# A change to a kernel

A Trainium2 kernel in raw Bass. Each change is traced through the code before it is run; then its result is given, and at the end why.

## The inputs

From the reference program:

~~~python
D_MODEL = 1024
BATCH = 1
SEQ = 512
DEPTH = 1
MIX_WIDTH = D_MODEL
ATTN_WIDTH = D_MODEL // 2
GDN_WIDTH = MIX_WIDTH - ATTN_WIDTH
DIFF_HEAD_DIM = 128
DIFF_QK_DIM = DIFF_HEAD_DIM // 2
DIFF_HEADS = ATTN_WIDTH // DIFF_HEAD_DIM
ATTN_BLOCK = 128
GDN_HEAD_DIM = 128
GDN_HEADS = GDN_WIDTH // GDN_HEAD_DIM
CONV_WIDTH = 4
GDN_CHUNK = 64
IN_COLS = 3 * ATTN_WIDTH + 4 * GDN_WIDTH + 2 * GDN_HEADS
N_KEYS = 128
N_EXPERTS = N_KEYS * N_KEYS
PEER_HEADS = 8
PEER_TOPK = 16
PEER_KEY_DIM = 256
PEER_HALF = PEER_KEY_DIM // 2
PEER_BLOCK = 128
MOD_CHUNKS = 6
NORM_EPS = 1e-6
NEG_INF = -1e30
kernel_name = "hymba_diffattn_gdn_peer_layer"
_drawn_inputs = setup_inputs
def setup_inputs(seed: int = 0) -> dict:
    key = jax.random.key(seed)
    ks = jax.random.split(key, 24)
    D = D_MODEL
    def nrm(k, shape, scale):
        return jax.random.normal(k, shape, jnp.float32) * scale
    dt = jnp.exp(jax.random.uniform(ks[10], (DEPTH, GDN_HEADS), jnp.float32,
                                    minval=math.log(1e-3), maxval=math.log(1e-1)))
    return {
        "x": nrm(ks[0], (BATCH, SEQ, D), 1.0),
        "c": nrm(ks[1], (BATCH, D), 1.0),
        "w_mod": nrm(ks[2], (DEPTH, D, MOD_CHUNKS * D), 0.5 * D ** -0.5),
        "b_mod": nrm(ks[3], (DEPTH, MOD_CHUNKS * D), 0.01),
        "pre_mix_gain": 1.0 + nrm(ks[4], (DEPTH, D), 0.02),
        "post_mix_gain": 1.0 + nrm(ks[5], (DEPTH, D), 0.02),
        "pre_ffn_gain": 1.0 + nrm(ks[6], (DEPTH, D), 0.02),
        "post_ffn_gain": 1.0 + nrm(ks[7], (DEPTH, D), 0.02),
        "w_in": nrm(ks[8], (DEPTH, D, IN_COLS), D ** -0.5),
        "conv_w": nrm(ks[9], (DEPTH, CONV_WIDTH, 3 * GDN_WIDTH), CONV_WIDTH ** -0.5),
        "a_log": jnp.log(jax.random.uniform(ks[11], (DEPTH, GDN_HEADS), jnp.float32,
                                             minval=1.0, maxval=16.0)),
        "dt_bias": dt + jnp.log(-jnp.expm1(-dt)),
        "lambda_q1": nrm(ks[12], (DEPTH, DIFF_QK_DIM), 0.1),
        "lambda_k1": nrm(ks[13], (DEPTH, DIFF_QK_DIM), 0.1),
        "lambda_q2": nrm(ks[14], (DEPTH, DIFF_QK_DIM), 0.1),
        "lambda_k2": nrm(ks[15], (DEPTH, DIFF_QK_DIM), 0.1),
        "attn_norm_gain": 1.0 + nrm(ks[16], (DEPTH, DIFF_HEAD_DIM), 0.02),
        "gdn_norm_gain": 1.0 + nrm(ks[17], (DEPTH, GDN_HEAD_DIM), 0.02),
        "w_out": nrm(ks[18], (DEPTH, MIX_WIDTH, D), MIX_WIDTH ** -0.5),
        "w_query": nrm(ks[19], (DEPTH, D, PEER_HEADS * PEER_KEY_DIM), D ** -0.5),
        "sub_keys": nrm(ks[20], (DEPTH, PEER_HEADS, 2, N_KEYS, PEER_HALF), PEER_HALF ** -0.5),
        "expert_down": nrm(ks[21], (DEPTH, N_EXPERTS, D), D ** -0.5),
        "expert_up": nrm(ks[22], (DEPTH, N_EXPERTS, D), D ** -0.5),
    }
def setup_inputs(seed=0):
    import zlib
    import numpy as np
    out = dict(_drawn_inputs(seed))
    spreads = {}
    factors = {'post_ffn_gain': 8.0, 'lambda_q2': 4.591, 'gdn_norm_gain': 3.018}
    for name, (base, spread) in spreads.items():
        noise = np.random.default_rng([zlib.crc32(name.encode()), seed]).standard_normal(out[name].shape)
        drawn = base * np.exp(spread * noise) if base else spread * noise
        out[name] = __import__('jax').numpy.asarray(drawn.astype(out[name].dtype))
    for name, factor in factors.items():
        out[name] = (out[name] * factor).astype(out[name].dtype)
    return out
~~~

## The kernel

This version passes the check below. Parts that the changes do not touch are left out, as marked.

~~~python
import math
from contextlib import ExitStack
import concourse.bass as bass
from concourse import mybir
F32 = mybir.dt.float32
F32R = mybir.dt.float32r
BF16 = mybir.dt.bfloat16
I32 = mybir.dt.int32
U32 = mybir.dt.uint32
ALU = mybir.AluOpType
ACT = mybir.ActivationFunctionType
AX_X = mybir.AxisListType.X
P = 128
D = 1024
SEQ = 512
KD = D // P
NB = SEQ // P
H = 4
HD = 128
QK = 64
CH = 128
NCH = SEQ // CH
CJ = 64
EPS = 1e-6
NEG = -1e30
LOG_FLOOR = -1e4
LOWEST = -3.4e38
LAMBDA_INIT = 0.8 - 0.6 * math.exp(0.0)
PH = 8
TOPK = 16
N_TILES = 128
T_KQ, T_GDN, T_Z, T_OUT, T_QUERY = 8, 12, 24, 28, 36
SLOT0 = T_KQ + 1
N_MOD = 48
T_DOWN = 52
T_UP = T_DOWN + N_TILES
T_ALL = T_UP + N_TILES
RAW = 4
SPLIT = 2
AHEAD = RAW + 2
WSLOT = 4
BEST = (3, 25, 57, 89)
NG = NB - 1
TD = NG * P
ROWS = 8
PICKS = PH * TOPK
APICK = 8
MGROUP = 16
DOWN_BANK = (6, 7, 4, 5)
GATE_TILE = 116
GATE_BANK = (4, 0)
CELLS = N_TILES * P * TD
# ... lines 53 to 59 stand in the diff
WARM = 11
WARM_QUERY = 6
FINISH = (3, 0, 1, 2)
def mod_order(m):
    half, r = divmod(m, 24)
    return (3 * half + r % 2, r // 2) if r < 16 else (3 * half + 2, r - 16)
def build(nc, x, c, mod_tiles, mod_bias_col, gain_cols, in_tiles,
          ba_w, conv_col, a_log, dt_bias, lambdas, head_gain_cols, out_tiles, query_tiles, keys_t,
          expert_tiles, out):
    act_dram = nc.dram_tensor("act_scratch", (N_TILES, P, SEQ), F32).ap()
    gate_flat = nc.dram_tensor("gate_scratch", (CELLS + NG * P * PICKS,), F32).ap()
    gate_dram = gate_flat[0:CELLS].rearrange("(n p t) -> n p t", n=N_TILES, p=P)
    block_l = nc.dram_tensor("block_l_scratch", (P, 256), F32).ap()
    block_t = nc.dram_tensor("block_t_scratch", (P, 512), F32).ap()
    x1_dram = nc.dram_tensor("x1_scratch", (NB, P, D), F32).ap()
    with ExitStack() as ctx:
        def sem(name):
            return ctx.enter_context(nc.semaphore(name))
        cursor = [17408]
        def at(name, shape, dt, offset=None):
            size = 2 if dt == BF16 else 4
            for n in shape[1:]:
                size *= n
            offset = cursor[0] if offset is None else offset
            cursor[0] = offset + (size + 31) // 32 * 32
            assert cursor[0] <= 229344, (name, cursor[0])
            return nc.alloc_sbuf_tensor_at(name, shape, dt, offset=offset)
        ident = at("ident", [P, P], F32)
        acol = at("acol", [P, 2, KD], F32)
        bcol = at("bcol", [P, 2, KD], F32)
        gaincol = at("gaincol", [P, 4, KD], F32)
        modbcol = at("modbcol", [P, 6, KD], F32)
        small = at("small", [P, 64], F32)
        iota16 = at("iota16", [P, TOPK], BF16)
        iotaN = at("iotaN", [P, P], F32)
        gate_m_at = cursor[0]
        gate_m = at("gate_m", [P, D], F32)
        gate_f = at("gate_f", [P, D], F32)
        raw = at("raw", [P, RAW, D], F32)
        whi = at("whi", [P, SPLIT, D], F32R)
        wlo = at("wlo", [P, SPLIT, D], F32R)
        acts = cursor[0]
        act_hi = at("act_hi", [P, KD, SEQ], F32R)
        act_lo = at("act_lo", [P, KD, SEQ], F32R)
        phase = cursor[0]
        xn = at("xn", [P, NB, D], F32)
        LT = at("LT", [P, NB, 512], F32, phase)
        kdec = at("kdec", [P, NB, 512], F32)
        LMA = at("LMA", [P, NB, H * CJ], F32, cursor[0] - 2 * 512 * 4)
        modx = at("modx", [P, 4, D], F32, phase)
        l2r = at("l2r", [P, 8, SEQ], F32, phase)
        modr = at("modr", [P, 8, D], F32)
        cursor[0] -= 4 * D * 4
        onat = at("onat", [P, NB, D], F32, cursor[0] - 4 * D * 4)
        xs2 = at("xs2", [P, NB, D], F32, cursor[0] - 4 * D * 4)
        kq = cursor[0]
        kaT = at("kaT", [P, H, SEQ], F32)
        qaT = at("qaT", [P, H, SEQ], F32)
        osq = at("osq", [P, NB * D], F32, kq)
# ... lines 119 to 178 left out
        def mask4(m):
            return masks[:, m, :].unsqueeze(1).to_broadcast([P, H, P])
# ... lines 181 to 219 left out
        bank = [ctx.enter_context(nc.psum_tensor(f"bank{i}", [P, 512], F32)) for i in range(8)]
        cursor[0] = phase
        S = at("S", [P, NB, 2 * PH, P], F32)
# ... lines 223 to 245 left out
        idx_cell = at("idx_cell", [P, NG, P], U32)
        merged = at("merged", [P, NG, P], F32)
# ... lines 248 to 334 left out
        s_lt = sem("L_scaled_then_block_inverses")
        s_blk = sem("blocks_moved")
        s_zt = sem("unit_blocks_then_zeroed_T")
        s_vt = sem("gdn_vk_transposed")
        s_vtd = sem("gdn_qk_and_vk_scaled")
        s_lm = sem("inv_masked")
        s_pp = sem("inv_P")
        s_pc = sem("inv_P_copied")
        s_tt = sem("inv_update")
        s_td = sem("inv_T_ready")
        s_uw = sem("gdn_uw")
        s_uwc = sem("gdn_uw_copied")
        s_qg = sem("q_decayed")
        s_car = sem("scan_state_decayed")
        s_osq = sem("gdn_head_squares")
        s_asq = sem("attn_head_squares_then_roots")
        s_ona = sem("attn_heads_normed")
        s_wS = sem("scan_wS")
        s_vn = sem("scan_vnew")
        s_kv = sem("scan_kv")
        s_qkv = sem("scan_outputs")
        s_st = sem("scan_state")
        s_oc = sem("scan_out_copied")
        s_oms = sem("head_mean_squares")
        s_omr = sem("head_roots")
        s_on = sem("heads_normed")
        s_oT = sem("o_transposed")
        s_ohi = sem("o_hi")
        s_olo = sem("o_lo")
        s_xr = sem("x_again_landed")
        s_rx = sem("x1_inverse_root")
        s_yg = sem("y_gated")
        s_x1 = [sem(f"x1_ready{b}") for b in range(NB)]
        s_x1o = sem("x1_stored")
        s_key = sem("keys_landed")
        s_qT = sem("query_copied")
        s_qs = sem("key_scores")
        s_S = sem("key_scores_copied")
        s_act = sem("gelu_done")
        s_ast = [sem(f"act_stored{i}") for i in range(2)]
        s_best = sem("topk_best")
        s_gexp = sem("topk_exp")
        s_zm = sem("zeros_made")
        s_zst = sem("gate_cells_zeroed")
        s_mrg = sem("merged_gates_ready")
        s_sct = [sem(f"gate_groups_scattered{i}") for i in range(2)]
        s_ain, AIN0 = s_modl[0:4], 16 * 6
        s_gin, GIN0 = s_modl[4:8], 16 * 6
        s_cf = sem("coef_ready")
        s_chi = sem("coef_hi")
        s_clo = sem("coef_lo")
        s_x1l = sem("x1_landed")
        s_idx = sem("sparse_picks_ready")
        s_asp = [sem(f"picked_acts_landed{i}") for i in range(2)]
        s_csp = sem("picked_coefs_ready")
        s_rowl = [sem(f"picked_row_pair_landed{i}") for i in range(ROWS // 2)]
        s_axpy = sem("picked_row_added")
        s_yb = sem("y_block_done")
# ... lines 393 to 399 stand in the diff
        def mod_slot(m):
            if m < 16:
                t = modr[:, m % 8, :]
            elif 36 <= m < 40:
                home = zs[:] if m < 38 else qkvT[:, 8:12, :]
                t = home.rearrange("p (a b) n -> p a (b n)", a=2)[:, m % 2, :]
            elif m < 40:
                t = modx[:, m % 4, :] if m % 8 < 4 else modr[:, m % 4, :]
            else:
                t = modf[:, m % 8, :]
            return t, s_modl[m % 8], 16 * (m // 8 + 1)
        def raw_wait(eng, n):
            eng.wait_ge(s_raw[n % RAW], 16 * (n // RAW + 1))
        l_flat = LT[:].rearrange("p t (h n) -> p (t h) n", h=H)
        t_flat = Tm[:].rearrange("p t (h n) -> p (t h) n", h=H)
        l_cells = block_l.rearrange("(b g) (k m) -> b k g m", b=8, k=16)
        t_cells = block_t[:, 0:256].rearrange("(b g) (m n) -> b m g n", b=8, m=16)
        tt_flat = TT[:].rearrange("p t (h n) -> p (t h) n", h=H)
        tt_cells = block_t[:, 256:512].rearrange("(b g) (c m) -> b c g m", b=8, c=16)
        block = ctx.enter_context(nc.Block())
        @block.sync
        def _(sp):
            dq = sp.dma_start
            dq(c_row[0:1, :], c.unsqueeze(0)).then_inc(s_crow, 16)
            for b in range(NB):
                dq(xn[:, b, :], x[b]).then_inc(s_x[b], 16)
            for dst, src in [(gaincol[:], gain_cols), (modbcol[:], mod_bias_col), (baw[:], ba_w)]:
                dq(dst, src).then_inc(s_c, 16)
            def load_mod(m):
                if m == 16:
                    sp.wait_ge(s_xT, KD)
                if 8 <= m < 40:
                    sp.wait_ge(s_modu, m - 7)
                dst, landed, _ = mod_slot(m)
                dq(dst, mod_tiles[m]).then_inc(landed, 16)
            def load_raw(n, src, form=None):
                if n >= RAW:
                    sp.wait_ge(s_lo, n - RAW + 1)
                dst = raw[:, n % RAW, :]
                if form is not None:
                    dst = dst.rearrange(form, c=H)
                dq(dst, src).then_inc(s_raw[n % RAW], 16)
            first_kq = in_tiles[8:8 + H].rearrange("c p (q j) -> p c q j", q=4)
            for m in range(16):
                load_mod(m)
                if m % 4 == 3:
                    for n in (m // 2 - 1, m // 2):
                        if n % 2 == 0:
                            load_raw(n, in_tiles[n // 2])
                        else:
                            load_raw(n, first_kq[:, :, n // 2, :], "p (c j) -> p c j")
            for dst, src in [(mrow[:, 0:48], conv_col),
                             (hgain, head_gain_cols),
                             (alog4, a_log.partition_broadcast(P)),
                             (dt4, dt_bias.partition_broadcast(P)),
                             (lam_in, lambdas.partition_broadcast(P))]:
                dq(dst, src).then_inc(s_hc, 16)
            gate_cells = gate_flat[0:CELLS].rearrange("(p q) -> p q", p=P)
            for n in range(T_KQ, T_OUT):
# ... lines 459 to 470 left out
                for q in range(max(2 * (n - FILL_FROM), 0), min(2 * (n - FILL_FROM) + 2, FILLS)):
                    dq(gate_cells[:, q * NB * SEQ:(q + 1) * NB * SEQ],
                       zeros[:].rearrange("p t n -> p (t n)")).then_inc(s_zst, 16)
# ... lines 474 to 510 left out
            def down_tiles(t0, count):
                with sp.Fori(0, count // 4) as i:
                    for j in range(4):
                        t = i * 4 + (t0 + j)
                        sp.wait_ge(s_act, t + 1)
# ... lines 516 to 526 left out
            sp.wait_ge(s_idx, 1)
            for r in range(2):
                sp.wait_ge(s_sct[r], 8 * PICKS * NG)
# ... lines 530 to 565 left out
        def _(pool):
# ... lines 567 to 592 left out
                return ap.rearrange("p (h n) -> p h n", h=H)
            pool.wait_ge(s_lo, T_KQ)
            lo(T_KQ, T_KQ)
            pool.wait_ge(s_lo, SLOT0 + 1)
            lo(SLOT0 + 1, SLOT0 + 1)
            pool.wait_ge(s_baT, 1)
            g.memset(zeros[:], 0.0).then_inc(s_zm, 1)
            lo(SLOT0 + 2, SLOT0 + 2)
            lows(SLOT0 + 3, T_Z)
            pool.wait_ge(s_mx, 13)
            g.memset(tblk[:], 0.0)
            g.drain()
            g.memset(tblk[:].rearrange("p m n -> p (m n)")[:, 0:256:17], 1.0).then_inc(s_zt, 1)
            for n in range(T_Z, T_OUT):
                pool.wait_ge(s_hi, n + 1)
                g.tensor_tensor(wlo[:, n % SPLIT, :].rearrange("p (k m) -> p k m", k=KD),
                                z_natural[:, :, (n - T_Z) * P:(n - T_Z + 1) * P],
                                whi[:, n % SPLIT, :].bitcast(F32).rearrange("p (k m) -> p k m", k=KD),
                                ALU.subtract).then_inc(s_lo, 1)
            pool.wait_ge(s_pt, H * NB)
            g.memset(Tm[:], 0.0)
            pool.wait_ge(s_av, H * NB)
            g.memset(TT[:], 0.0)
            g.memset(PM[:, :, 0:H * CJ], 0.0).then_inc(s_zt, 1)
            pool.wait_ge(s_lt, NB + 1)
            for n in range(T_OUT, T_OUT + 2):
                lo(n, n)
            for t in range(NB):
                pool.wait_ge(s_tm, t + 1)
                g.tensor_copy(odd_T(t).rearrange("p (q b) -> p q b", b=32),
                              side(Tm[:, t, :], 4, 1)).then_inc(s_od, 1)
            pool.wait_ge(s_kg, 2 * NB)
            pool.wait_ge(s_ce, NB)
            for b in range(NB):
                q = qkvT[:, 0:H, b * P:(b + 1) * P]
                last = g.tensor_tensor(q, q, by_head(egT[:, b, :]), ALU.mult)
            last.then_inc(s_qg, 1)
            pool.wait_ge(s_uw, NB)
            for c in range(NCH - 1):
                pool.wait_ge(s_st, c + 1)
                g.tensor_tensor(by_head(carried), by_head(state[:]),
                                g_last[:, 4 * c:4 * c + 4].unsqueeze(2).to_broadcast([P, H, P]),
                                ALU.mult).then_inc(s_car, 1)
            for n in range(T_OUT + 2, T_QUERY):
                pool.wait_ge(s_hi, n + 1)
                h, l = out_weights(n)
                g.tensor_tensor(l[:], raw[:, n % RAW, :].rearrange("p (a n) -> p a n", a=2),
                                h[:].bitcast(F32), ALU.subtract).then_inc(s_lo, 1)
            for n in range(2):
                pool.wait_ge(s_hi, T_QUERY + n + 1)
                g.tensor_tensor(wlo4[:, 2 + n, :], raw[:, (T_QUERY + n) % RAW, :],
                                whi4[:, 2 + n, :].bitcast(F32), ALU.subtract).then_inc(s_lo, 1)
            for n in range(T_QUERY + 2, T_QUERY + 4):
                lo(n, n)
            lows(T_QUERY + 4, T_DOWN)
            for n in range(T_DOWN, T_DOWN + POOL_DOWN):
                pool.wait_ge(s_hi, n + 1)
                g.tensor_tensor(wlo4[:, n % WSLOT, :], raw[:, n % RAW, :],
# ... lines 651 to 673 stand in the diff
                for k in range(q * APICK, (q + 1) * APICK):
                    g.indirect_dma_start(
                        out=asp[:, k:k + 1], out_offset=None, in_=act_cells,
                        in_offset=bass.IndirectOffsetOnAxis(ap=idx_act[:, k:k + 1], axis=0)
                    ).then_inc(s_asp[q % 2], 16)
            def gather_rows(q):
                for k in range(q * APICK, (q + 1) * APICK):
                    if k >= ROWS:
                        pool.wait_ge(s_axpy, k - ROWS + 1)
                    g.indirect_dma_start(
# ... lines 684 to 691 stand in the diff
            for q in range(1, PICKS // APICK):
                gather_acts(q)
                gather_rows(q)
        @block.scalar
        def _(act):
            sc = nc.scalar
            def hi(n):
                if T_Z <= n < T_OUT:
                    if n == T_Z:
                        for q in range(RAW):
                            raw_wait(act, T_Z + q)
                    act.wait_ge(s_used, n - SPLIT + 1)
                    sc.copy(whi[:, n % SPLIT, :].rearrange("p (k m) -> p k m", k=KD),
                            z_natural[:, :, (n - T_Z) * P:(n - T_Z + 1) * P]).then_inc(s_hi, 1)
                    return
                raw_wait(act, n)
                if n >= T_DOWN or T_QUERY <= n < T_QUERY + 2:
                    sc.copy(whi4[:, n % WSLOT if n >= T_DOWN else 2 + n - T_QUERY, :],
                            raw[:, n % RAW, :]).then_inc(s_hi, 1)
                    return
                if T_QUERY + 2 <= n < T_QUERY + 4:
                    act.wait_ge(s_used, T_QUERY)
                elif n >= SPLIT:
                    act.wait_ge(s_used, n - SPLIT + 1)
                sc.copy(whi[:, n % SPLIT, :], raw[:, n % RAW, :]).then_inc(s_hi, 1)
            act.wait_ge(s_pool, 1)
            sc.activation(rx[:, 0:1], eps_t, ACT.Silu)
            for b in range(2):
                act.wait_ge(s_x[b], 16)
                sc.activation(qkvT[:, 2 * b:2 * b + 2, :], xn[:, b, :].rearrange("p (a n) -> p a n", a=2),
                              ACT.Square, accum_out=ssq[:, b:b + 1]).then_inc(s_ssq, 1)
            act.wait_ge(s_cb, 1)
            for half in range(2):
                last = sc.activation(gate_f[:, half * 512:(half + 1) * 512], bank[half][:], ACT.Silu)
            last.then_inc(s_cc, 1)
            sc.activation(rx[:, 1:2], eps_t, ACT.Sqrt)
            act.wait_ge(s_ssq, 2)
            act.wait_ge(s_xsd, 2)
            sc.activation(rstd, ssq, ACT.Sqrt, scale=1.0 / D, bias=eps_t).then_inc(s_rt, 1)
            act.wait_ge(s_rr, 1)
            for b in range(NB):
                sc.mul(diag[:, b, :], ident[:], rstd[:, b:b + 1]).then_inc(s_dg, 1)
            def x_copied(k):
                act.wait_ge(s_xT, k + 1)
                sc.copy(qkvT[:, k, :], bank[k][:]).then_inc(s_xcp, 1)
            def h_made(k):
                act.wait_ge(s_cols, k + 1 if k < 2 else k // 2 + 2)
                if k >= 4:
                    act.wait_ge(s_hlo, k - 3)
                if k == 0:
                    act.wait_ge(s_xT, 1)
                else:
                    act.wait_ge(s_xcp, k)
                sc.activation(wk[:, k % 4, :], bank[0][:] if k == 0 else qkvT[:, k, :], ACT.Identity,
                              bias=bcol[:, 0, k:k + 1], scale=acol[:, 0, k:k + 1]).then_inc(s_hf, 1)
                act.wait_ge(s_hf, k + 1)
                sc.copy(act_hi[:, k, :], wk[:, k % 4, :]).then_inc(s_hhi, 1)
            act.wait_ge(s_c, 16 * 3)
# ... lines 750 to 1009 left out
            for b in range(NB):
                if b < NB - 1:
                    act.wait_ge(s_yb, b + 1)
# ... lines 1013 to 1044 left out
            def hi_of_down(i, j, t0):
                n = T_DOWN + 3 + t0 + j
                act.wait_ge(s_raw[n % RAW], i * 16 + 16 * (n // RAW + 1))
                sc.copy(whi4[:, n % WSLOT, :], raw[:, n % RAW, :]).then_inc(s_hi, 1)
            def gelu_of(i, j, t0, guarded=True):
                act.wait_ge(s_used, i * 4 + (T_DOWN + t0 + j + 1))
                if guarded:
                    act.wait_ge(s_ast[j % 2], i * 32 + 16 * ((t0 + j) // 2))
                sc.activation(aout[:, j % 2, :], bank[DOWN_BANK[j]][:], ACT.Gelu).then_inc(s_act, 1)
            def down_tiles(t0, count):
                with act.Fori(0, count // 4) as i:
                    for j in range(4):
                        hi_of_down(i, j, t0)
                        gelu_of(i, j, t0)
            def picked_exp(b):
                act.wait_ge(s_best, b + 1)
                sc.activation(pick[:, 2, :], best[:].rearrange("p h k -> p (h k)"),
                              ACT.Exp).then_inc(s_gexp, 1)
            hi(T_DOWN + 2)
            for j in range(4):
                hi_of_down(0, j, 0)
                gelu_of(0, j, 0, j >= 2)
                if j == BEST[0] - 2:
                    picked_exp(0)
            at_tile = 4
            for b in range(1, NB):
                down_tiles(at_tile, BEST[b] - 1 - at_tile)
                at_tile = BEST[b] - 1
                picked_exp(b)
            down_tiles(at_tile, GATE_TILE - at_tile)
            gate_copy(1)
            down_tiles(GATE_TILE, N_TILES - 4 - GATE_TILE)
            def round_coef(t, j):
                act.wait_ge(s_cf, t + 1)
                sc.copy(chi[:, j % WSLOT, :], coef[:, j % WSLOT, :]).then_inc(s_chi, 1)
            for j in range(4):
                hi_of_down(0, j, N_TILES - 4)
                gelu_of(0, j, N_TILES - 4)
                if j >= 1:
                    round_coef(j - 1, j - 1)
            def up_ahead(t, i, j, more):
                if more:
                    act.wait_ge(s_used, t + T_UP)
                    round_coef(t + 3, j + 3)
                    n = T_UP + 3 + j
                    act.wait_ge(s_raw[n % RAW], i * 16 + 16 * (n // RAW + 1))
                    sc.copy(whi4[:, n % WSLOT, :], raw[:, n % RAW, :]).then_inc(s_hi, 1)
            with act.Fori(0, N_TILES // 4 - 1) as i:
                for j in range(4):
                    up_ahead(i * 4 + j, i, j, True)
            up_ahead(N_TILES - 4, N_TILES // 4 - 1, 0, True)
            def out_square(b, half):
                w = slice(half * 512, (half + 1) * 512)
                return sc.activation(ysq[:, b, w], ysp[:, w] if b == NG else bank[2 * b + half][:],
                                     ACT.Square, accum_out=ssq2[:, 2 * b + half:2 * b + half + 1])
            for n, b in enumerate(FINISH):
                for half in range(2):
                    if b < NG:
                        act.wait_ge(s_yb, NB - 1 + 2 * b + half + 1)
# ... lines 1104 to 1111 stand in the diff
        @block.tensor
        def _(pe):
            mm = nc.tensor.matmul
            def split_wait(n):
                pe.wait_ge(s_lo, n + 1)
            def column_tile(slot, out_bank, h_low=None, whi=whi, wlo=wlo, between=None, at=(2, 4)):
                for k in range(KD):
                    if between is not None and k in at:
                        between(k - at[0])
                    if h_low is not None:
                        pe.wait_ge(s_hlo, h_low + k + 1)
                    w = slice(k * P, (k + 1) * P)
                    mm(out_bank[:], whi[:, slot, w], act_hi[:, k, :], start=(k == 0), stop=False)
                    mm(out_bank[:], whi[:, slot, w], act_lo[:, k, :], start=False, stop=False)
                    last = mm(out_bank[:], wlo[:, slot, w], act_hi[:, k, :], start=False,
                              stop=(k == KD - 1))
                last.then_inc(s_used, 1)
            def first_kq_part(slot, q):
                for c in range(H):
                    for kk in range(2):
                        k = 2 * q + kk
                        w = slice((2 * c + kk) * P, (2 * c + kk + 1) * P)
                        mm(bank[4 + c][:], whi[:, slot, w], act_hi[:, k, :], start=(k == 0), stop=False)
                        mm(bank[4 + c][:], whi[:, slot, w], act_lo[:, k, :], start=False, stop=False)
                        last = mm(bank[4 + c][:], wlo[:, slot, w], act_hi[:, k, :], start=False,
                                  stop=(k == KD - 1))
                last.then_inc(s_used, 1)
            pe.wait_ge(s_pool, 1)
            pe.wait_ge(s_crow, 16)
            for half in range(2):
                last = mm(bank[half][:], ones[0:1, :], c_row[0:1, half * 512:(half + 1) * 512],
                          start=True, stop=True)
            last.then_inc(s_cb, 1)
            for _ in range(WARM):
                mm(bank[2][:, 0:P], ident[:], ident[:], start=True, stop=True)
            pe.wait_ge(s_cc, 1)
            for k in range(KD):
                for b in range(NB):
                    if k == 0:
                        pe.wait_ge(s_dg, b + 1)
                    last = mm(bank[k][:, b * P:(b + 1) * P], xn[:, b, k * P:(k + 1) * P], diag[:, b, :],
                              start=True, stop=True)
                last.then_inc(s_xT, 1)
            def natural_by_block(q):
                for kk in range(2):
                    k = 2 * q + kk
                    pe.wait_ge(s_hlo, k + 1)
                    w = slice(kk * 512, (kk + 1) * 512)
                    for b in range(NB):
                        a = slice(b * P, (b + 1) * P)
                        mm(bank[b][:], act_hi[:, k, a], whi[:, 0, w], start=(k == 0), stop=False)
                        mm(bank[b][:], act_hi[:, k, a], wlo[:, 0, w], start=False, stop=False)
                        last = mm(bank[b][:], act_lo[:, k, a], whi[:, 0, w], start=False,
                                  stop=(k == KD - 1))
                last.then_inc(s_used, 1)
            for n in range(T_KQ):
                split_wait(n)
                if n < 2:
                    pe.wait_ge(s_xcp, (3, KD - 1)[n])
# ... lines 1171 to 1487 left out
            for b in range(NB):
# ... lines 1489 to 1501 left out
                if b < NB - 1:
                    last.then_inc(s_yb, 1)
# ... lines 1504 to 1549 left out
            def down_tile(i, j, free):
                t = i * 4 + j
                pe.wait_ge(s_lo, t + (T_DOWN + 1))
                if free:
                    pe.wait_ge(s_act, t - 3)
# ... lines 1555 to 1578 left out
            def up_tile(t, j, start):
                pe.wait_ge(s_lo, t + (T_UP + 1))
                pe.wait_ge(s_clo, t + 1)
                for b in range(NG):
                    if start and b == 2:
                        pe.wait_ge(s_act, N_TILES)
# ... lines 1585 to 1592 left out
            for t in range(N_TILES - 4, N_TILES - LAST):
                up_tile(t, t % 4, False)
            for b in range(NG):
                for half in range(2):
                    for t in range(N_TILES - LAST, N_TILES):
# ... lines 1598 to 1601 left out
                    last.then_inc(s_yb, 1)
        @block.vector
        def _(dve):
            v = nc.vector
            tt, ts, stt = v.tensor_tensor, v.tensor_scalar, v.scalar_tensor_tensor
            def bc(ap16, t):
                return ap16[:, 4 * t:4 * t + 4].unsqueeze(2).to_broadcast([P, H, P])
# ... lines 1609 to 1624 left out
            tt(masks[:, MT:MT + 6, :], masks[:, MT:MT + 6, :],
               lt.unsqueeze(1).to_broadcast([P, 6, P]), ALU.mult)
# ... lines 1627 to 1729 left out
            tt(th(g16(G_Y)), ba[:, :, 4:8], dt4.unsqueeze(1).to_broadcast([P, NB, H]), ALU.add)
# ... lines 1731 to 1741 left out
            stt(out=th(g16(G_LOG)), in0=th(g16(G_SP)), scalar=-1.0,
                in1=alog4.unsqueeze(1).to_broadcast([P, NB, H]), op0=ALU.mult, op1=ALU.mult)
# ... lines 1744 to 1803 left out
            for s in range(H * NB):
# ... lines 1805 to 1809 left out
                if s == H * NB - 1:
                    attn_out(s - 2)
                    dve.wait_ge(s_zst, 16 * FILLS)
# ... lines 1813 to 1830 left out
            def masked(n):
# ... lines 1832 to 1836 left out
                tt((LMA if n < NB else LM)[:, t, 0:H * CJ].rearrange("p (h q b) -> p h q b", h=H, b=2 << k),
                   odd[:, :, :, 1, :], pair.unsqueeze(1).to_broadcast([P, H, CJ // (2 << k), 2 << k]),
                   ALU.mult).then_inc(s_lm, 1)
            def block_inverses():
                dve.wait_ge(s_blk, L_LOADED)
                dve.wait_ge(s_zt, 1)
                for k in range(15):
# ... lines 1844 to 1847 left out
                    tt(prod, lblk[:, k, n:16].unsqueeze(2).to_broadcast([P, m, n]),
                       tblk[:, k, 0:n].unsqueeze(1).to_broadcast([P, m, n]), ALU.mult)
# ... lines 1850 to 1895 left out
            for b in range(NB):
                o = by_head(onat[:, b, 0:512])
                tt(o, o, o_ms[:, 8 * b:8 * b + 4].unsqueeze(2).to_broadcast([P, H, P]),
# ... lines 1899 to 1903 left out
            def normed_heads(t):
# ... lines 1905 to 1909 left out
                tt(by_head(o), by_head(o), rows.unsqueeze(2).to_broadcast([P, H, P]),
# ... lines 1911 to 2033 left out
            def sparse_picks():
                ts(idx_row[:], esp[:], float(N_TILES * P), None, ALU.add)
                ts(idx_act[:], esp[:], float(SEQ), tokcol[:, NG:NB], ALU.mult, ALU.add)
                v.tensor_copy(gsp[:], pick[:, 2, :]).then_inc(s_idx, 1)
            def merge(b):
                for k in range(0, PICKS, 8):
# ... lines 2040 to 2046 left out
                stt(out=spare[:], in0=spare[:], scalar=float(CELLS + b * P * (PICKS - 1)), in1=cell[:],
# ... lines 2048 to 2053 left out
                tt(idx_cell[:, b, :], cell[:], spare[:], ALU.add)
                junk = cand[:].rearrange("p h n -> p (h n)").rearrange("p (k n) -> p k n", n=P)
                for k in range(PICKS):
                    if k % 16 == 0:
                        v.drain()
                    last = stt(out=junk[:, k % 16, :], in0=esp[:], scalar=esp[:, k:k + 1], in1=pick[:, 2, :],
                               op0=ALU.is_equal, op1=ALU.mult, accum_out=merged[:, b, k:k + 1])
                    if k % MGROUP == MGROUP - 1:
                        last.then_inc(s_mrg, 1)
# ... lines 2063 to 2069 left out
            def candidates(b, h):
                tt(cand[:, h, :].rearrange("p (a c) -> p a c", a=TOPK),
                   top[:, b, 2 * h, :].unsqueeze(2).to_broadcast([P, TOPK, TOPK]),
                   top[:, b, 2 * h + 1, :].unsqueeze(1).to_broadcast([P, TOPK, TOPK]), ALU.add)
# ... lines 2074 to 2094 left out
            def retrieve(b):
# ... lines 2096 to 2105 left out
                tt(best[:], best[:], gsum[:, 0:PH].unsqueeze(2).to_broadcast([P, PH, TOPK]),
                   ALU.subtract).then_inc(s_best, 1)
                flat = match[:].rearrange("p h k a -> p (h k) a")
                for m, (op, arg) in enumerate([(ALU.logical_shift_right, 4), (ALU.bitwise_and, 15)]):
# ... lines 2110 to 2113 left out
                    tt(flat, posf[:].unsqueeze(2).to_broadcast([P, P, TOPK]),
                       iota16[:].unsqueeze(1).to_broadcast([P, P, TOPK]), ALU.is_equal)
# ... lines 2116 to 2118 left out
                    tt(match[:], match[:], half.unsqueeze(2).to_broadcast([P, PH, TOPK, TOPK]), ALU.mult)
# ... lines 2120 to 2132 left out
                tt(g3, g3, gsum[:, PH:2 * PH].unsqueeze(2).to_broadcast([P, PH, TOPK]), ALU.mult)
                v.drain()
                if b < NG:
                    merge(b)
                else:
                    for m in range(40, N_MOD):
                        mod_tile(m)
                        if m % 3 == 0:
                            splits(1)
                    gate_columns(1)
                    sparse_picks()
            for n in range(2 * PH):
                early_lists(n)
            for b in range(NB):
                retrieve(b)
            splits(T_UP - split[0])
            def coef_of(t):
                j = t % RAW
                dve.wait_ge(s_ain[j], AIN0 + 16 * (t // RAW + 1))
                dve.wait_ge(s_gin[j], GIN0 + 16 * (t // RAW + 1))
                tt(coef[:, t % WSLOT, :], a_in[:, j, :], g_in[:, j, :], ALU.mult).then_inc(s_cf, 1)
            def clo_of(t):
                dve.wait_ge(s_chi, t + 1)
                tt(clo[:, t % WSLOT, :], coef[:, t % WSLOT, :], chi[:, t % WSLOT, :].bitcast(F32),
                   ALU.subtract).then_inc(s_clo, 1)
            def add_row(k):
                q = k // APICK
                if k % APICK == 0:
                    w = slice(k, k + APICK)
                    dve.wait_ge(s_asp[q % 2], 16 * APICK * (q // 2 + 1))
                    tt(csp[:, w], asp[:, w], gsp[:, w], ALU.mult).then_inc(s_csp, 1)
                v.drain()
                dve.wait_ge(s_rowl[k % ROWS // 2], 32 * (k // ROWS + 1))
                c = csp[:, k:k + 1]
                if k == 0:
                    ts(ysp[:], rows[:, 0, :], c, None, ALU.mult).then_inc(s_axpy, 1)
                else:
                    stt(out=ysp[:], in0=rows[:, k % ROWS, :], scalar=c, in1=ysp[:], op0=ALU.mult,
                        op1=ALU.add).then_inc(s_axpy, 1)
            for t in range(4):
                coef_of(t)
            v.drain()
            for t in range(3):
                splits(1)
                clo_of(t)
            v.drain()
            coef_of(4)
            added = 0
            for t in range(N_TILES - 3):
                clo_of(t + 3)
                while added < min(PICKS, (t - 4) * 11 // 10):
                    add_row(added)
                    added += 1
                splits(1)
                if t + 5 < N_TILES:
                    coef_of(t + 5)
            while added < PICKS:
                add_row(added)
                added += 1
            def finish(n):
                b = FINISH[n]
# ... lines 2194 to 2206 stand in the diff
                for half in range(2):
                    w = slice(half * 512, (half + 1) * 512)
                    last = stt(out=yo[:, b, w], in0=yo[:, b, w], scalar=rstd[:, b:b + 1], in1=x1[:, b, w],
                               op0=ALU.mult, op1=ALU.add)
                    if half == 1 or n == NB - 1:
                        last.then_inc(s_yo[b], 1)
            dve.wait_ge(s_x1l, 16 * NB)
            for n in range(NB):
                finish(n)
def kernel(**inputs):
    import numpy as np
    import concourse.bacc as bacc
    from concourse import mybir as mb
    from concourse.bass_utils import run_bass_kernel_spmd
    a = {k: np.asarray(v) for k, v in inputs.items()}
    w_mod = a["w_mod"][0].reshape(D, 6, KD, P).transpose(1, 2, 3, 0)
    b_mod = a["b_mod"][0].reshape(6, KD, P)
    def column_tiles(w):
        n = w.shape[1] // P
        return w.reshape(KD, P, n, P).transpose(2, 1, 0, 3).reshape(n, P, D)
    def natural_tiles(w):
        n = w.shape[1] // 512
        return w.reshape(4, 2, P, n, 512).transpose(3, 0, 2, 1, 4).reshape(4 * n, P, D)
    w_in = a["w_in"][0]
    A = 512
    qa, ka, va = w_in[:, 0:A], w_in[:, A:2 * A], w_in[:, 2 * A:3 * A]
    qkv, z = w_in[:, 3 * A:6 * A], w_in[:, 6 * A:7 * A]
    ba = w_in[:, 7 * A:7 * A + 2 * H]
    down = a["expert_down"][0].reshape(N_TILES, P, KD, P).transpose(0, 3, 2, 1).reshape(N_TILES, P, D)
    up = a["expert_up"][0].reshape(N_TILES, P, D)
    arrays = {
        "x": a["x"].reshape(NB, P, D),
        "c": a["c"].reshape(D),
        "mod_tiles": np.stack([w_mod[mod_order(m)] for m in range(N_MOD)]),
        "mod_bias_col": b_mod.transpose(2, 0, 1),
        "gain_cols": np.concatenate([a["pre_mix_gain"], a["pre_ffn_gain"], a["post_mix_gain"],
                                     a["post_ffn_gain"]]).reshape(4, KD, P).transpose(2, 0, 1),
        "in_tiles": np.concatenate([natural_tiles(va), natural_tiles(z),
                                    np.stack([column_tiles(ka), column_tiles(qa)], 1).reshape(8, P, D),
                                    column_tiles(qkv)]),
        "ba_w": ba.reshape(KD, P, 2 * H).transpose(1, 0, 2),
        "conv_col": a["conv_w"][0].reshape(4, 12, P).transpose(2, 1, 0).reshape(P, 48),
        "a_log": a["a_log"][0],
        "dt_bias": a["dt_bias"][0],
        "lambdas": np.concatenate([a[f"lambda_{n}"][0] for n in ("q1", "q2", "k1", "k2")]),
        "head_gain_cols": np.stack([a["attn_norm_gain"][0], a["gdn_norm_gain"][0]], 1),
        "out_tiles": natural_tiles(a["w_out"][0]),
        "query_tiles": column_tiles(a["w_query"][0]),
        "keys_t": a["sub_keys"][0].reshape(2 * PH, P, P).transpose(2, 0, 1),
        "expert_tiles": np.concatenate([down, up]),
    }
    nc = bacc.Bacc("TRN2", target_bir_lowering=False, num_devices=1)
    feed, args = {}, []
    for name, v in arrays.items():
        v = np.ascontiguousarray(v)
        feed[f"in_{name}"] = v
        args.append(nc.dram_tensor(f"in_{name}", v.shape, mb.dt.from_np(v.dtype), kind="ExternalInput").ap())
    out = nc.dram_tensor("out", (NB, P, D), mb.dt.from_np(np.dtype("float32")), kind="ExternalOutput").ap()
# ... lines 2265 to 2267 left out
~~~

## The check

Each version is built for the chip and then run in the instruction-level simulator with its race detector on. The run must end, and the outputs must be finite and agree with the reference within bounds. A version can fail by a data race, a semaphore race, a deadlock, NaN or inf, wrong values, a read of memory that it has not written, or a refusal by the build. The simulator fills memory that was never written with NaN and refuses most reads of bytes that still belong to an earlier tile.

## Change 1, to the kernel above

~~~diff
--- before.py
+++ after.py
@@ -53,7 +53,8 @@
 SGROUP = 8
 FIRST_PACED, LAST_PACED = 7, 124
 POOL_DOWN = 9
-LAST = 2
+ROWS_AHEAD = (2, 64)
+LAST = 3
 EARLY = 28
 FILLS, FILL_FROM = 24, 13
 GDN_ORDER = (4, 5, 6, 7, 0, 1, 2, 3, 8, 9, 10, 11)
@@ -393,7 +394,6 @@
         s_yq = sem("y_squares")
         s_yqa = sem("y_first_half_squares")
         s_ym = sem("y_mean_square")
-        s_ysq = sem("y_half_squared")
         s_yr = sem("y_root")
         s_yo = [sem(f"out_ready{b}") for b in range(NB)]
         s_out = sem("out_stored")
@@ -651,23 +651,6 @@
                                 whi4[:, n % WSLOT, :].bitcast(F32), ALU.subtract).then_inc(s_lo, 1)
             act_cells = act_dram.rearrange("n p s -> (n p s)").unsqueeze(1)
             expert_rows = expert_tiles.rearrange("n p d -> (n p) d")
-            gate_cells = gate_flat.unsqueeze(1)
-            pool.wait_ge(s_zst, 16 * FILLS)
-            for b in range(NG):
-                for k in range(PICKS):
-                    if k % MGROUP == 0:
-                        pool.wait_ge(s_mrg, (b * PICKS + k) // MGROUP + 1)
-                    q = (b * PICKS + k) // SGROUP
-                    if k % SGROUP == 0 and q >= 2:
-                        pool.wait_ge(s_sct[q % 2], 16 * SGROUP * (q // 2))
-                    paced = [FIRST_PACED + m * (LAST_PACED - FIRST_PACED) // (NG * PICKS)
-                             for m in (b * PICKS + k - 1, b * PICKS + k)]
-                    if paced[1] > paced[0] or (b, k) == (0, 0):
-                        pool.wait_ge(s_act, paced[1])
-                    g.indirect_dma_start(
-                        out=gate_cells,
-                        out_offset=bass.IndirectOffsetOnAxis(ap=idx_cell[:, b, k:k + 1], axis=0),
-                        in_=merged[:, b, k:k + 1], in_offset=None).then_inc(s_sct[q % 2], 16)
             def gather_acts(q):
                 if q >= 2:
                     pool.wait_ge(s_csp, q - 1)
@@ -684,8 +667,26 @@
                         out=rows[:, k % ROWS, :], out_offset=None, in_=expert_rows,
                         in_offset=bass.IndirectOffsetOnAxis(ap=idx_row[:, k:k + 1], axis=0)
                     ).then_inc(s_rowl[k % ROWS // 2], 16)
-            pool.wait_ge(s_idx, 1)
-            gather_rows(0)
+            gate_cells = gate_flat.unsqueeze(1)
+            pool.wait_ge(s_zst, 16 * FILLS)
+            for b in range(NG):
+                for k in range(PICKS):
+                    if k % MGROUP == 0:
+                        pool.wait_ge(s_mrg, (b * PICKS + k) // MGROUP + 1)
+                    q = (b * PICKS + k) // SGROUP
+                    if k % SGROUP == 0 and q >= 2:
+                        pool.wait_ge(s_sct[q % 2], 16 * SGROUP * (q // 2))
+                    paced = [FIRST_PACED + m * (LAST_PACED - FIRST_PACED) // (NG * PICKS)
+                             for m in (b * PICKS + k - 1, b * PICKS + k)]
+                    if paced[1] > paced[0] or (b, k) == (0, 0):
+                        pool.wait_ge(s_act, paced[1])
+                    if (b, k) == ROWS_AHEAD:
+                        pool.wait_ge(s_idx, 1)
+                        gather_rows(0)
+                    g.indirect_dma_start(
+                        out=gate_cells,
+                        out_offset=bass.IndirectOffsetOnAxis(ap=idx_cell[:, b, k:k + 1], axis=0),
+                        in_=merged[:, b, k:k + 1], in_offset=None).then_inc(s_sct[q % 2], 16)
             for r in range(2):
                 pool.wait_ge(s_ast[r], 16 * (N_TILES // 2))
             gather_acts(0)
@@ -1104,8 +1105,6 @@
                     elif half == 0:
                         act.wait_ge(s_axpy, PICKS)
                     last = out_square(b, half)
-                    if half == 0:
-                        last.then_inc(s_ysq, 1)
                 last.then_inc(s_yq, 1)
                 act.wait_ge(s_ym, NB + n + 1)
                 sc.activation(rstd[:, b:b + 1], rstd[:, b:b + 1], ACT.Sqrt).then_inc(s_yr, 1)
@@ -2194,13 +2193,14 @@
                 def by_gate(half):
                     w = slice(half * 512, (half + 1) * 512)
                     tt(yo[:, b, w], ysp[:, w] if b == NG else bank[2 * b + half][:], gate_f[:, w], ALU.mult)
-                dve.wait_ge(s_ysq, n + 1)
-                by_gate(0)
+                for half in range(2):
+                    if b < NG:
+                        dve.wait_ge(s_yb, NB - 1 + 2 * b + half + 1)
+                    by_gate(half)
                 dve.wait_ge(s_yq, NB + n + 1)
                 tt(rstd[:, b:b + 1], ssq2[:, 2 * b:2 * b + 1], ssq2[:, 2 * b + 1:2 * b + 2], ALU.add)
                 v.drain()
                 ts(rstd[:, b:b + 1], rstd[:, b:b + 1], 1.0 / D, EPS, ALU.mult, ALU.add).then_inc(s_ym, 1)
-                by_gate(1)
                 dve.wait_ge(s_yr, NB + n + 1)
                 v.reciprocal(rstd[:, b:b + 1], rstd[:, b:b + 1])
                 v.drain()
~~~

### Trace

**Step 1. The hunks in order.**
- Constants: `ROWS_AHEAD = (2, 64)` is new; `LAST` goes from 2 to 3 (PE tail loops, `s_yb`, banks 0 to 5).
- The semaphore `s_ysq` is no longer declared.
- Pool: the scatter loop (`s_zst`, `s_mrg`, `s_sct`, `s_act`, `gate_cells`) is removed from above `gather_acts`.
- Pool: the same loop returns below `gather_rows`; `pool.wait_ge(s_idx, 1)` and `gather_rows(0)` move inside it, at b = 2, k = 64 (`rows`, `idx_row`, `s_rowl`).
- ACT: the `s_ysq` increment on the half-0 `out_square` is removed.
- DVE `finish`: the wait on `s_ysq` goes; both `by_gate` halves run first, behind `s_yb` when `b < NG`; `by_gate(1)` leaves its place after `s_yq` (`bank[2 * b + half]`, `ysp`, `yo`).

**Step 2. Moving the scatter loop.** Only two function definitions lie between the old and new place, and they issue nothing. The Pool stream is the same apart from `gather_rows(0)`. Every use of `s_ysq` in the printed lines (declaration, increment, wait) is removed together.

**Step 3. Can the earlier wait on `s_idx` hang?** The group size gives `16 * SGROUP * (q // 2)`; 384 scatters form 48 groups, 24 per semaphore, 24 × 128 = 3072, which matches `8 * PICKS * NG` = 3072. At (2, 64) the index is 320, q = 40, and `paced[1]` = 7 + 320 × 117 // 384 = 104. The `s_mrg` wait is 320 // 16 + 1 = 21.

`s_idx` is raised by `sparse_picks()` in `retrieve(3)`, after `merge(2)` has raised `s_mrg` to 24. ACT runs `picked_exp(3)` at tile `BEST[3] - 1` = 88, below 104. The Pool's remaining 64 scatters are needed by `sp.wait_ge(s_sct[r], 8 * PICKS * NG)`, which SP reaches only after its own `sp.wait_ge(s_idx, 1)`. The printed lines give `s_idx` no dependence on the last 64 scatters, so no cycle forms. The bodies of `mod_tile`, `splits` and `gate_columns` are left out.

**Step 4. Are `idx_row` and `rows` safe at the earlier point?** `idx_row` is written by the first `ts` of `sparse_picks`, and the increment sits on the `tensor_copy` that ends it; the wait moves along with the gather, so that edge is as before. For k = 0 to 7, `k >= ROWS` is false, so no `s_axpy` wait applies. Each `s_rowl[k % ROWS // 2]` gets two increments of 16, and `add_row` waits for 32 at k < 8; the counts hold. The write into `rows` now follows `s_act >= 104` instead of `paced` at index 383, 7 + 383 × 117 // 384 = 123. The allocation of `rows` is left out, so whether it aliases something live between tiles 104 and 123 cannot be settled.

**Step 5. `LAST = 3`.** `range(N_TILES - 4, N_TILES - LAST)` gives t = 124 only. The tail then runs t = 125, 126, 127 for each (b, half), needing slots `t % WSLOT` = 1, 2, 3 live together; four slots exist. ACT's last refill, `up_ahead(124, 31, 0, True)`, waits `s_used >= 124 + T_UP`, then writes `chi` slot 3 and `whi4` slot (180 + 3) % 4 = 3 for tile 127, replacing tile 123, which that count covers. It does not depend on tiles 125 or 126. `last.then_inc(s_yb, 1)` still fires once per (b, half): six increments on top of the earlier three, giving 4 to 9. The tail's waits, lines 1598 to 1601, are left out.

**Step 6. `finish(0)`, b = 3.** `by_gate` reads `ysp` in SBUF, written by DVE's own last `stt` in `add_row(127)`, which increments `s_axpy`. Before, the chain was `s_axpy` → `act.wait_ge(s_axpy, PICKS)` → `s_ysq` → DVE. Now `b < NG` is false, so no wait applies. Between the last `stt` and `by_gate(0)` stands only `dve.wait_ge(s_x1l, 16 * NB)`, a DMA count unrelated to `ysp`; the `v.drain()` in `add_row` comes before its `stt`, not after.

Is `add_row(127)` adjacent? The inner loop adds up to `(t - 4) * 11 // 10`: t = 120 gives 127, t = 121 gives 128. So row 127 is added at t = 121, and trips 121 to 124 follow with `splits(1)`, `coef_of(126)`, `coef_of(127)` and `clo_of` up to 127. The Trainium skill, "VectorE: DVE Perf Modes", says a same-engine read after write is stale without a semaphore, and that one intervening DVE op removes it. Intervening ops exist here. A formal edge by semaphore or drain is not printed, so this stays a lesser suspicion.

**Step 7. `finish(1)`, b = 0: do ACT and DVE meet in one PSUM bank?** ACT's lines are `act.wait_ge(s_yb, NB - 1 + 2 * b + half + 1)` followed by `out_square`, which reads `bank[2 * b + half][:]`. DVE's new lines are `dve.wait_ge(s_yb, NB - 1 + 2 * b + half + 1)` followed by `by_gate(half)`, which reads the same `bank[2 * b + half][:]`.

| n | b | half | bank | `s_yb` value for both engines |
|---|---|---|---|---|
| 1 | 0 | 0 | 0 | 4 |
| 1 | 0 | 1 | 1 | 5 |
| 2 | 1 | 0, 1 | 2, 3 | 6, 7 |
| 3 | 2 | 0, 1 | 4, 5 | 8, 9 |

Both engines read all 128 partitions and all 512 columns, released by the same PE increment.

In the old code `by_gate(0)` followed `s_ysq`, raised by ACT's completed half-0 read, and `by_gate(1)` followed `s_yq`, raised by the half-1 read. Both edges are gone: `s_ysq` is deleted, and the `s_yq` wait now comes after both reads.

Does another edge order them? ACT reaches b = 0 after `act.wait_ge(s_ym, NB + 1)` and the Sqrt of n = 0. DVE reaches `finish(1)` after `dve.wait_ge(s_yr, NB + 1)`, raised by that Sqrt. Both therefore start trip n = 1 from the same event, and nothing from ACT's bank-0 read is awaited before DVE's bank-0 read, nor the reverse: `s_ym` for n = 1 is awaited by ACT only after its squares.

The Trainium skill, "PSUM — Partial Sum Buffer", states that two different engines on one bank and quadrant at once raise a collision, ScalarE read against VectorE read included. Bank 0 is read unordered by ACT and DVE, and the same holds for banks 1 to 5.

**Step 8. Remaining edges in `finish`.** PE write to DVE read is covered by the new `s_yb` wait. `s_yq`, `s_ym` and `s_yr` keep their counts. `by_gate(1)` now writes `yo` before `s_yq`, unordered with ACT's write of `ysq`; both allocations are left out. The `yo` read by the final `stt` still follows `v.drain()`.

**Step 9. Weighing.** The unordered ACT and DVE reads of bank 0 at n = 1 follow from printed lines alone and lack an edge on every schedule. The `ysp` read of step 6, the `rows` aliasing of step 4 and the `yo`/`ysq` question are only possible, and each would also be a data race. No deadlock or build refusal was found. The forecast is a failure by a PSUM bank conflict in `finish`.

Verdict before the run: it fails with a data race (chance of passing: 10 in 100).

### Result

The version failed with a data race.

~~~text
PsumBankConflict: PSUM bank conflict (core 0): DVE READ(bank0) and the earlier Activation READ(bank0) both use PSUM bank 0, partitions 0-31, and nothing orders them: the earlier instruction is Activation instruction #878 and engine DVE is only synchronized with Activation instructions through #877.
Prior Instruction I-4273 : ACT Activation wait:S[y_block_done]>=4 out=[dt.float32@ysq_153_set:[[4096, 128], [1, 512]], dt.float32@small_54_set+32:[[64, 128], [1, 1]]] in=[dt.float32@bank0_set:[[512, 128], [1, 512]], 0, 1, 0] func=ActivationFunctionType.Square 
Current Instruction I-10905 : DVE TensorTensor wait:S[y_block_done]>=4 out=[dt.float32@yo_155_set:[[4096, 128], [1, 512]]] in=[dt.float32@bank0_set:[[512, 128], [1, 512]], dt.float32@gate_f_58_set:[[1024, 128], [1, 512]]] op=AluOpType.mult 
~~~

## Trying a fix

Step 7 found it: the DVE TensorTensor is `by_gate(0)` of `finish(1)`, the Activation Square #878 is `out_square(0, 0)`; both wait `S[y_block_done]>=4` on bank0. The `s_yq` wait must precede both `by_gate` halves, which covers banks 0 to 5 and step 6's `ysp` too.

~~~diff
--- before.py
+++ after.py
@@ -2194,9 +2194,9 @@
                     w = slice(half * 512, (half + 1) * 512)
                     tt(yo[:, b, w], ysp[:, w] if b == NG else bank[2 * b + half][:], gate_f[:, w], ALU.mult)
+                dve.wait_ge(s_yq, NB + n + 1)
                 for half in range(2):
                     if b < NG:
                         dve.wait_ge(s_yb, NB - 1 + 2 * b + half + 1)
                     by_gate(half)
-                dve.wait_ge(s_yq, NB + n + 1)
                 tt(rstd[:, b:b + 1], ssq2[:, 2 * b:2 * b + 1], ssq2[:, 2 * b + 1:2 * b + 2], ALU.add)
                 v.drain()
~~~

`s_yq` rises with ACT's second square, so both bank reads precede DVE's, and for b = 3 it follows `s_axpy` at `PICKS`. ACT needs nothing from these `by_gate` calls before that increment, so no cycle forms, and no count changes. `s_ysq` stays gone and both halves still precede `s_ym`. The left-out allocation of `rows` and the left-out tail waits under `LAST = 3` could still hide a second fault; success is likelier. Chance of passing: 84 in 100.

The patched version passed the check.

The run confirms that reads behind `s_yq` no longer meet ACT's in banks 0 to 5; the patched version was not run on a chip. The fault is cured, with more order than needed: `by_gate(0)` now also waits for the half-1 Square. That gives up the overlap of `by_gate(0)` with that Square, and the change's `by_gate` ahead of `s_yq`. The guard on `ysp` was not tested alone.

## Why change 1 failed

The deciding rule comes from the Trainium skill, "PSUM — Partial Sum Buffer": two engines may not use one bank and quadrant at once, reads against reads included. Before the change, `dve.wait_ge(s_ysq, n + 1)` guarded `by_gate(0)` and `dve.wait_ge(s_yq, NB + n + 1)` guarded `by_gate(1)`.

A chip would be harmed when the reads overlap: that page reports status 1004 and mostly wrong data for colliding readers.

The trace in hindsight. The forecast before the first run was right. Step 7 decided it; for banks 1 to 5 the conflict follows from the code and was not reported by the run.

Step 6 says "stands only `dve.wait_ge(s_x1l, 16 * NB)`". That is false: `splits(1)`, `coef_of(126)`, `coef_of(127)` and `clo_of` up to 127 also stand there, as its next paragraph corrects. Its sentence that a formal edge "is not printed" is also too strong. `coef_of(126)` comes after the last `stt` in DVE's in-order queue, and its `s_cf` increment is awaited by `round_coef(126, ...)`, whose `s_chi` increment `clo_of(126)` awaits before `finish(0)`.

Steps 3, 4, 5 and 8 rested in part on left-out lines. The patched version keeps `ROWS_AHEAD` and `LAST = 3`, and its pass clears the hang, `rows` and slot doubts in the simulator only. The `ysp` read of step 6 precedes I-10905 on DVE and drew no report; the patched version orders it through `s_axpy` and `s_yq`. The `yo`/`ysq` doubt of step 8 drew no report either, and the moved wait now puts both writes of `yo` after ACT's writes of `ysq` in the same trip.

To carry over. When a change replaces a wait on another reader with a wait on the producer, check whether ScalarE and VectorE then read the same PSUM bank and quadrant behind the same increment. Two engines that use one bank and quadrant need an order between themselves, even when both only read.
